# A change to a kernel

A Trainium2 kernel in raw Bass. Each change is traced through the code before it is run; then its result is given, and at the end why.

## The inputs

From the reference program:

~~~python
D_MODEL = 2048
BATCH = 1
SEQ = 256
DEPTH = 1
D_MIX = D_MODEL
D_FOURIER = D_MIX // 2
N_FOURIER_GROUPS = 4
FOURIER_GROUP = D_FOURIER // N_FOURIER_GROUPS
D_MLSTM = D_MIX - D_FOURIER
N_MLSTM_HEADS = 4
HEAD_V = D_MLSTM // N_MLSTM_HEADS
HEAD_QK = HEAD_V // 2
D_QK = N_MLSTM_HEADS * HEAD_QK
N_GATES = 4 * N_MLSTM_HEADS
D_IN = D_FOURIER + 2 * D_QK + 2 * D_MLSTM + N_GATES
CHUNK = 64
D_FF = 5632
CONV_W = 3
N_MOD = 6
EPS = 1e-6
M_INIT = -1e30
SSM_WIDTH = 1024
SSM_GROUP = 16
SSM_GROUPS = SSM_WIDTH // SSM_GROUP
SSM_STATE = 64
DT_MIN = 1e-3
DT_MAX = 1e-1
N_HEADS = 16
N_KV = 4
HEADS_PER_KV = N_HEADS // N_KV
HEAD_DIM = 64
CMP_LEN = 32
CMP_STRIDE = 16
CMP_HID = 256
SEL_BLOCK = 64
N_SEL = 16
WINDOW = 512
Q_BLOCK = 128
SEL_FORCE = 1e4
NEG_INF = -1e30
N_BUCKETS = 32
MAX_DIST = 1024
Q_COLS = N_HEADS * HEAD_DIM
KV_COLS = N_KV * HEAD_DIM
NSA_GATE_COLS = 3 * N_HEADS
IN_COLS = SSM_WIDTH + Q_COLS + 6 * KV_COLS + NSA_GATE_COLS + 2 * D_MODEL
def setup_inputs(seed=0):
    out = dict(first_inputs(seed))
    for name, value in second_inputs(seed + 1).items():
        if name != "x":
            out[name + "_2"] = value
    return out
def setup_inputs(seed=0):
    import zlib
    import numpy as np
    out = dict(_drawn_inputs(seed))
    spreads = {}
    factors = {'norm1_w': 6.776,
     'mlstm_norm_w': 8.0,
     'norm2_w': 7.417,
     'b_conv': 7.484,
     'ssm_a_re_2': 200.0,
     'cmp_pos_2': 6.415,
     'ffn2_post_g_2': 3.473,
     'ssm_a_im_2': 31.44,
     'ssm_log_dt_2': 33.72,
     'ssm_b_re_2': 43.624,
     'ssm_b_im_2': 43.52,
     'ssm_c_re_2': 43.784,
     'ssm_c_im_2': 43.64}
    for name, (base, spread) in spreads.items():
        noise = np.random.default_rng([zlib.crc32(name.encode()), seed]).standard_normal(out[name].shape)
        drawn = base * np.exp(spread * noise) if base else spread * noise
        out[name] = jnp.asarray(drawn.astype(out[name].dtype))
    for name, factor in factors.items():
        out[name] = (out[name] * factor).astype(out[name].dtype)
    return out
~~~

## The kernel

This version passes the check below. Parts that the changes do not touch are left out, as marked.

~~~python
import math
from contextlib import ExitStack
import numpy as np
import concourse.bass as bass
from concourse import mybir
F32 = mybir.dt.float32
F32R = mybir.dt.float32r
ACT = mybir.ActivationFunctionType
ALU = mybir.AluOpType
AX = mybir.AxisListType
ds = bass.ds
P = 128
T = 256
# ... lines 14 to 61 left out
def build(nc, I, out):
    plan = stream_plan()
    ctx = ExitStack()
    def sem(name):
        return ctx.enter_context(nc.semaphore(name))
# ... lines 67 to 69 left out
        at = here[0] if at is None else at
# ... lines 71 to 81 left out
    OV = here[0]
    hid_hi = sb("hid_hi", 24 * T, F32R)
    hid_lo = sb("hid_lo", 24 * T, F32R)
    FN = here[0]
    f_nat = sb("f_nat", MT * D)
    RB = here[0]
    row = sb("row", D)
# ... lines 89 to 95 left out
    TT = here[0]
# ... lines 97 to 137 left out
    pt2 = sb("pt2", 28 * T, at=OV)
# ... lines 139 to 177 left out
    bt = sb("bt", 2 * 512, at=OV + 36864)
    cc = sb("cc", 2 * 4 * P, at=OV + 40960)
    cw = sb("cw", 2 * 512, at=OV + 45056)
    trig = sb("trig", 512, at=FN)
    sine = sb("sine", 2 * 512, at=FN + 2048)
    cosine = sb("cosine", 2 * 512, at=FN + 6144)
    rot_r = sb("rot_r", 512, at=FN + 10240)
    rot_i = sb("rot_i", 512, at=FN + 12288)
    ct = sb("ct", 4 * P, at=FN + 14336)
    backs = sb("backs", 4 * 512, at=RB)
    z_r = sb("z_r", 512, at=TT)
    z_i = sb("z_i", 512, at=TT + 2048)
# ... lines 190 to 193 left out
    ps = ctx.enter_context(nc.psum_tensor("ps", [P, 8 * 512], F32))
# ... lines 195 to 208 left out
    names = """const_in tab_in tab_ready raw_turned cols_made c_in csilu_made mod_made x_in
# ... lines 210 to 222 left out
        cc_made rot_made xs_made sg_in glu_a glu_e glu_r wo_sum wo_hi mixed_made
        """.split()
    S = {n: sem(n) for n in names}
# ... lines 226 to 232 left out
    def bank(b, a=0, n=512, parts=P):
        return ps[0:parts, b * 512 + a:b * 512 + a + n]
    def chunk(t, k, m=None):
        t, at = (t[0], 2 * k * T + t[1]) if isinstance(t, tuple) else (t, k * T)
        return t[:, at:at + T] if m is None else t[:, at + m * P:at + (m + 1) * P]
# ... lines 238 to 297 left out
        def tiles(w, off=0):
# ... lines 299 to 363 left out
    def _(pool):
# ... lines 365 to 415 left out
        def spread_row(src, at=0):
# ... lines 417 to 479 left out
        def spread_b(c):
            if c:
                pool.wait_ge(S["bt_made"], 2 * c)
            for v in range(2):
                for jj in range(4):
                    for g in range(2):
                        at = v * 512 + jj * P + 32 * jj + 16 * g
                        last = pool.tensor_copy(bn[64 * g:64 * g + 64, at:at + 16],
                                                bc[64 * g:64 * g + 64, v * 512 + (4 * c + jj) * 16:v * 512 + (4 * c + jj + 1) * 16])
# ... lines 489 to 492 left out
        for pr in range(16):
# ... lines 494 to 498 left out
            for k, (w, z) in enumerate(((cosine, z_r), (sine, z_i), (cosine, z_i), (sine, z_r))):
# ... lines 500 to 535 left out
    def rows_cols(half, m, n=0, width=HALF, swapped=False):
        at = m * HALF + n * 512
        return ps[:, ds(2048 - half * 2048 + at if swapped else half * 2048 + at, width)]
# ... lines 539 to 543 left out
    def pair_banks(pb, s):
        return ps[:, (pb + 2 * s) * 512:(pb + 2 * s + 2) * 512].rearrange("p (a v t) -> p a v t", v=2, t=T)
# ... lines 546 to 587 left out
        last = chunks - 2
# ... lines 589 to 624 left out
    def gate_rows(pe, n, b, wg):
        for k in range(KC):
            wh, wl = (w[:, k * n:(k + 1) * n] for w in wg)
            pe.matmul(bank(b, 0, T, n), wh, chunk(xt_hi, k), start=k == 0, stop=False)
            pe.matmul(bank(b, 0, T, n), wh, chunk(xt_lo, k), start=False, stop=False)
            last = pe.matmul(bank(b, 0, T, n), wl, chunk(xt_hi, k), start=False, stop=k == KC - 1)
# ... lines 631 to 640 left out
    def _(act):
# ... lines 642 to 691 left out
        def scaled_hi(n, g, gain):
            act.wait_ge(S["norm_turned"], 8 * n + g + 1)
            for k in range(2):
                c = 2 * g + k
                last = act.activation(chunk(xt_hi, c), bank(turn_bank(n, g), k * T, T), ACT.Copy,
# ... lines 697 to 897 left out
        def waves(pr):
# ... lines 899 to 902 left out
            link.then(act.activation(sine[:, at], trig[:, :], ACT.Sin, scale=6.283185))
            link.then(act.activation(trig[:, :], trig[:, :], ACT.Abs))
            act.activation(cosine[:, at], trig[:, :], ACT.Sin, scale=-6.283185,
                           bias=par[:, 16 * ST:16 * ST + 1]).then_inc(S["cos_made"], 1)
        def take_b(pr):
# ... lines 908 to 910 left out
            act.activation(bt[:, pr % 2 * 512:(pr % 2 + 1) * 512], bank(4), ACT.Copy).then_inc(S["bt_copied"], 1)
        def finish_y(c):
# ... lines 913 to 915 left out
            act.activation(chunk(ps_hi, c), v, ACT.Copy).then_inc(S["y_hi"], 1)
        def tile_out(t):
            act.wait_ge(split_used, plan["in2"][1] + t + 3)
            src = bank(TILE_BANK[t % 3], 0, T)
            if t < 28:
                last = act.activation(chunk(pt2, t), src, ACT.Copy, scale=DH ** -0.5 if 8 <= t < 16 else 1.0)
            else:
                if t >= 32:
                    act.wait_ge(sg_sent[t % 4], 16 * ((t - 28) // 4))
                last = act.activation(chunk(sg_out, t % 4), src, ACT.Sigmoid)
            last.then_inc(S["tile_copied"], 1)
        def send_gate(t):
            act.wait_ge(S["tile_copied"], 20 + t + 1)
            act.dma_start(sg_dram[t - 28], chunk(sg_out, t % 4)).then_inc(sg_sent[t % 4], 16)
# ... lines 930 to 1063 left out
    def _(dve):
# ... lines 1065 to 1109 left out
        def scaled_lo(n, g, gain):
            dve.wait_ge(S["norm_hi"], 8 * n + g + 1)
            for k in range(2):
                c = 2 * g + k
                last = dve.scalar_tensor_tensor(out=chunk(xt_lo, c), in0=bank(turn_bank(n, g), k * T, T),
                                                scalar=cols[:, gain + c:gain + c + 1], in1=chunk(xt_hi, c).bitcast(F32),
# ... lines 1116 to 1207 left out
        def ffn(n, boundary, after, scaled=nothing, rs_ready=nothing):
# ... lines 1209 to 1358 left out
        two = lambda a: a.rearrange("h (d t) -> h d t", d=2)
        for u in range(16):
# ... lines 1361 to 1370 left out
            elif u == 6:
                dve.wait_ge(S["gt_made"], 1)
                dve.wait_ge(S["const_in"], 32)
                for k in range(4):
                    last = dve.tensor_scalar(grow[:, k * T:(k + 1) * T], ps[0:4, 2560 + k * T:2560 + (k + 1) * T],
# ... lines 1376 to 1577 left out
                    take_post(e, 0)
                elif u == 14:
                    weigh_post(e, 0, n_rows)
            return after
        ffn(0, enter_ffn0, after_ffn0)
        ffn(1, enter_ffn1, after_post(4, 4, "down11"), scaled_ffn1, take_ffn1)
        pc = lambda i: par[:, i * ST:(i + 1) * ST]
        a_im = cols[:, C_AIM:C_AIM + ST]
        tt = lambda o, a, b, op: dve.tensor_tensor(o, a, b, op)
        def rates():
            link.then(dve.memset(par[:, 16 * ST:16 * ST + 1], math.pi / 2))
            link.then(dve.tensor_scalar(pc(1), cols[:, C_ARE:C_ARE + ST], -1e-4, None, ALU.min))
            dve.wait_ge(S["p_act"], 1)
            dve.tensor_tensor(pc(2), pc(1), pc(0), ALU.mult).then_inc(S["p_dve"], 1)
            tt(pc(8), pc(1), pc(1), ALU.mult)
            tt(pc(9), a_im, a_im, ALU.mult)
            link.then(tt(pc(3), a_im, pc(0), ALU.mult))
            c1 = 6.28125
            c2 = math.floor((TWO_PI - c1) * 2 ** 20) / 2 ** 20
            c3 = TWO_PI - c1 - c2
            tt(pc(8), pc(8), pc(9), ALU.add)
            link.then(dve.tensor_scalar(pc(10), pc(3), 1 / TWO_PI, ROUND, ALU.mult, ALU.add))
            link.then(dve.tensor_scalar(pc(10), pc(10), ROUND, None, ALU.subtract))
            for c in (c1, c2, c3):
                link.then(dve.scalar_tensor_tensor(out=pc(3), in0=pc(10), scalar=-c, in1=pc(3), op0=ALU.mult, op1=ALU.add))
            link.then(dve.tensor_scalar(pc(5), pc(3), 1 / TWO_PI, 0.5, ALU.mult, ALU.min))
            dve.tensor_scalar(pc(5), pc(5), -0.5, None, ALU.max).then_inc(S["p_dve"], 1)
            dve.reciprocal(pc(9), pc(8))
        def drives():
            dve.wait_ge(S["p_act"], 3)
            link.then(dve.tensor_scalar(pc(7), pc(7), -1.0, 1.0, ALU.mult, ALU.add))
            tt(pc(6), pc(6), pc(4), ALU.mult)
            link.then(tt(pc(7), pc(7), pc(4), ALU.mult))
            link.then(dve.tensor_scalar(pc(7), pc(7), -1.0, None, ALU.add))
            tt(pc(10), pc(7), pc(1), ALU.mult)
            tt(pc(11), pc(6), a_im, ALU.mult)
            tt(pc(12), pc(6), pc(1), ALU.mult)
            link.then(tt(pc(13), pc(7), a_im, ALU.mult))
            tt(pc(10), pc(10), pc(11), ALU.add)
            link.then(tt(pc(12), pc(12), pc(13), ALU.subtract))
            tt(pc(14), pc(10), pc(9), ALU.mult)
            link.then(tt(pc(15), pc(12), pc(9), ALU.mult))
        def angle(pr):
            if pr:
                dve.wait_ge(S["cos_made"], pr)
            for e in range(2):
                last = dve.tensor_scalar(trig[:, e * T:(e + 1) * T], trow[:, :],
                                         pc(5)[:, 2 * pr + e:2 * pr + e + 1], ROUND, ALU.mult, ALU.add)
            link.then(last)
            link.then(dve.tensor_scalar(trig[:, :], trig[:, :], ROUND, None, ALU.subtract))
            for e in range(2):
                part = slice(e * T, (e + 1) * T)
                last = dve.scalar_tensor_tensor(out=trig[:, part], in0=trow[:, :],
                                                scalar=pc(5)[:, 2 * pr + e:2 * pr + e + 1],
                                                in1=trig[:, part], op0=ALU.mult, op1=ALU.subtract)
            last.then_inc(S["ang_made"], 1)
        def make_c(c):
            dve.wait_ge(S["cc_made"], c + 1)
            if c:
                dve.wait_ge(S["y_made"], 2 * c)
            cr, ci = bank(5, 0, P), bank(5, P, P)
            f = [pc(14 + v)[:, 4 * c:4 * c + 4].unsqueeze(2).to_broadcast([P, 4, 32]) for v in range(2)]
            b3 = lambda a: a.rearrange("p (j n) -> p j n", n=32)
            t = [ct[:, k * P:(k + 1) * P] for k in range(4)]
            for o, a, b in ((0, cr, 0), (1, ci, 1), (2, cr, 1), (3, ci, 0)):
                last = tt(b3(t[o]), b3(a), f[b], ALU.mult)
            link.then(last)
            tt(t[0], t[0], t[1], ALU.subtract)
            link.then(tt(t[2], t[2], t[3], ALU.add))
            for k, (a, sign) in enumerate(((t[0], 1.0), (t[2], -1.0))):
                for jj in range(4):
                    at = k * 512 + jj * P + jj * 32
                    last = dve.scalar_tensor_tensor(out=cw[:, at:at + 32], in0=a[:, jj * 32:(jj + 1) * 32], scalar=sign,
                                                    in1=cmask[:, :], op0=ALU.mult, op1=ALU.mult)
            last.then_inc(S["cw_made"], 1)
            dve.wait_ge(S["cw_made"], c + 1)
        def turn_in(pr):
            at = slice(pr % 2 * 512, (pr % 2 + 1) * 512)
            dve.wait_ge(S["bu_made"], pr + 1)
            dve.wait_ge(S["cos_made"], pr + 1)
            if pr:
                dve.wait_ge(S["scan_made"], pr)
                dve.wait_ge(S["back_made"], pr)
            tt(rot_r[:, :], bank(2), cosine[:, at], ALU.mult)
            tt(z_r[:, :], bank(3), sine[:, at], ALU.mult)
            tt(rot_i[:, :], bank(3), cosine[:, at], ALU.mult)
            tt(z_i[:, :], bank(2), sine[:, at], ALU.mult).then_inc(S["rot_made"], 1)
        def scans(pr):
            dve.wait_ge(S["rot_made"], pr + 1)
            tt(rot_r[:, :], rot_r[:, :], z_r[:, :], ALU.add)
            link.then(tt(rot_i[:, :], rot_i[:, :], z_i[:, :], ALU.subtract))
            for src, dst in ((rot_r, z_r), (rot_i, z_i)):
                for e in range(2):
                    j = 2 * pr + e
                    last = dve.tensor_tensor_scan(dst[:, e * T:(e + 1) * T], pc(4)[:, j:j + 1].to_broadcast([P, T]),
                                                  src[:, e * T:(e + 1) * T], 0.0, ALU.mult, ALU.add)
            last.then_inc(S["scan_made"], 1)
        def sum_y(c):
            dve.wait_ge(S["y_made"], 2 * c + 2)
            if c >= 2:
                dve.wait_ge(S["y_lo"], c - 1)
            dve.scalar_tensor_tensor(out=hval[:, c % 2 * T:(c % 2 + 1) * T], in0=chunk(pt2, c),
                                     scalar=cols[:, C_SD + c:C_SD + c + 1], in1=bank(7, 0, T),
                                     op0=ALU.mult, op1=ALU.add).then_inc(S["y_sum"], 1)
        def rest_y(c):
            dve.wait_ge(S["y_hi"], c + 1)
            rest(chunk(ps_lo, c), hval[:, c % 2 * T:(c % 2 + 1) * T], chunk(ps_hi, c), S["y_lo"])
        def swap_keys(br):
            src = pt2[:, (20 + 4 * br) * T:(22 + 4 * br) * T]
            dve.tensor_copy(swp[0:64, br * 512:(br + 1) * 512], src[64:128, :])
            dve.tensor_copy(swp[64:128, br * 512:(br + 1) * 512], src[0:64, :]).then_inc(S["swapped"], 1)
        def blocks(x):
            raw = (raw_k, raw_v)[x]
            for g in range(NKV):
                src = pt2[g % 2 * 64:g % 2 * 64 + 64, (16 + 2 * x + g // 2) * T:(17 + 2 * x + g // 2) * T]
                tok = src.rearrange("p (i l two) -> p two l i", l=8, two=2)
                pos = pos_t[g % 2 * 64:g % 2 * 64 + 64, :].rearrange("p (l two) -> p two l", two=2)
                for two in range(2):
                    dst = raw[two * 64:two * 64 + 64, :].rearrange("p (l c) -> p l c", c=60)
                    for lh in range(2):
                        last = dve.tensor_tensor(
                            dst[:, 8 * lh:8 * lh + 8, 15 * g:15 * g + 15], tok[:, two, :, lh:lh + 15],
                            pos[:, two, 8 * lh:8 * lh + 8].unsqueeze(2).to_broadcast([64, 8, 15]), ALU.add)
            last.then_inc(S["raw_made"], 1)
        for t in range(60):
            if t == 0:
                split("in2", 0, 0, 0)
                post_tail(4, 4, 0.5, "down11")
                for q in range(4):
                    new_x(4, q)
                dve.sem_inc(S["x_made"], 1)
                split("in2", 0, 0, 1)
                total(5, 2, 2)
                mean_square()
                norm_scale(5)
                for g in range(8):
                    scaled_lo(3, g, C_MP)
            elif t < 28 and t > 1:
                split("in2", 0, 0, t)
            elif t >= 28:
                split("gg", 0, 0, t - 28)
            if t == 0:
                continue
            if t == 1:
                dve.wait_ge(S["wg_split_hi"], 2)
                dve.tensor_tensor(wg2_lo[:, :], wg_raw[:, :], wg2_hi[:, :].bitcast(F32), ALU.subtract).then_inc(S["wg_split"], 1)
            elif t == 3:
                rates()
                dve.wait_ge(S["pos_made"], 1)
                dve.tensor_copy(pos_t[:, :], bank(5, 0, 32)).then_inc(S["pos_copied"], 1)
            elif t == 5:
                drives()
                link.then(dve.memset(cw[:, :], 0.0))
            elif t == 6:
                dve.wait_ge(S["s5_in"], 16 * N_S5)
                angle(0)
                copy_gate_rows(dve, 48, 7, 1)
            elif t == 7:
                angle(1)
            elif t == 57:
                dve.wait_ge(S["tile_copied"], 48)
                dve.wait_ge(S["bn_made"], 8)
                for br in range(2):
                    swap_keys(br)
            for s in range(16):
                at = slot_start(s)
                if t == at + 1:
                    turn_in(s)
                elif t == at + 2:
                    scans(s)
# ... lines 1748 to 1914 left out
    def _(pe):
        pe.sem_inc(split_used, 2)
        def wide_steps(dst, at, ks):
            for k in ks:
                wh, wl = (w[:, at + k * P:at + (k + 1) * P] for w in (w_hi, w_lo))
                if k == KC - 1:
                    pe.matmul(dst[:, T:2 * T], wl, chunk(xt_hi, k), start=False, stop=False)
                    last = pe.matmul(dst, wh, both(k), start=False, stop=True)
                else:
                    pe.matmul(dst, wh, both(k), start=k == 0, stop=False)
                    last = pe.matmul(dst[:, T:2 * T], wl, chunk(xt_hi, k), start=False, stop=False)
# ... lines 1926 to 1929 left out
        def tile_unit(name, per_body, i, u, dst, xh=xt_hi, xl=xt_lo, k0=0, n=KC, w0=0, waits=True, done=True,
# ... lines 1931 to 1934 left out
            for k in range(n):
# ... lines 1936 to 1938 left out
                pe.matmul(dst, wh, chunk(xh, k0 + k), start=start and k == 0, stop=False)
                pe.matmul(dst, wh, chunk(xl, k0 + k), start=False, stop=False)
                last = pe.matmul(dst, wl, chunk(xh, k0 + k), start=False, stop=stop and k == n - 1)
# ... lines 1942 to 1944 left out
        def pair_tile(split_index, tile, dst, xh, xl, b):
            pe.wait_ge(split_made, split_index + 1)
            at = b * UNIT + tile * P
            for k in range(8):
                wh, wl = (w[:, at + k * T:at + k * T + P] for w in (w_hi, w_lo))
                pe.matmul(dst, wh, chunk(xh, k), start=k == 0, stop=False)
                pe.matmul(dst, wh, chunk(xl, k), start=False, stop=False)
                last = pe.matmul(dst, wl, chunk(xh, k), start=False, stop=k == 7)
            if tile:
                last.then_inc(split_used, 1)
        def rows_half(name, per_half, half, u0, split0, xh=xt_hi, xl=xt_lo, swapped=False, hid_base=None,
                      units=None, ready=None, quarters=False, after=nothing):
            for c in units or range(per_half):
# ... lines 1958 to 1963 left out
                if quarters and c == per_half - 1:
                    for n in range(2):
                        for kk in range(2):
                            k, at = 2 * c + kk, u % 2 * UNIT + kk * HALF + n * 512
                            wh, wl = (w[:, at:at + 512] for w in (w_hi, w_lo))
                            for m in range(MT):
                                dst = rows_cols(half, m, n, 512)
                                pe.matmul(dst, chunk(xh, k, m), wh, start=False, stop=False)
                                pe.matmul(dst, chunk(xh, k, m), wl, start=False, stop=False)
                                last = pe.matmul(dst, chunk(xl, k, m), wh, start=False, stop=kk == 1)
                        last.then_inc(split_used if n else S["quarter"], 1)
                    continue
                for kk in range(2):
                    k = 2 * c + kk
                    for m in range(MT):
                        a, b = chunk(xh, k, m), chunk(xl, k, m)
# ... lines 1980 to 2033 left out
        def narrow_part(name, u, dst, ks, norm_index, done=False):
            pe.wait_ge(split_made, plan[name][1] + u + 1)
            for k in ks:
# ... lines 2037 to 2040 left out
                pe.matmul(dst, wh, chunk(xt_hi, k), start=k == 0, stop=False)
                pe.matmul(dst, wh, chunk(xt_lo, k), start=False, stop=False)
                last = pe.matmul(dst, wl, chunk(xt_hi, k), start=False, stop=k == KC - 1)
# ... lines 2044 to 2110 left out
        def weigh_unit(b, weight, unit, start, stop):
            for j in range(4):
                part = unit[j // 2] if isinstance(unit, tuple) else unit[:, j // 2 * HALF:(j // 2 + 1) * HALF]
                last = pe.matmul(ps[32 * j:32 * j + 32, b * 512:(b + 1) * 512], weight.to_broadcast([P, 32]),
# ... lines 2115 to 2169 left out
        for k in range(4):
            for m in range(MT):
                last = pe.transpose(ps[0:4, 2560 + k * T + m * P:2560 + k * T + (m + 1) * P],
# ... lines 2173 to 2198 left out
        def four1(g):
            if g >= 2:
                pe.wait_ge(S["four1_copied"], g - 1)
            for m in range(MT):
                for k in range(2):
                    last = pe.matmul(bank(g % 2, m * T, T), chunk(projt, 2 * g + k, m),
# ... lines 2205 to 2216 left out
                four1(g + 1)
            scale_units((0, 3, 6, 8)[g], (3, 3, 2, 2)[g])
            pe.wait_ge(S["four1_copied"], g + 1)
            for c in range(2):
                for v, (at, n) in enumerate(((0, P + 1), (P + 1, P - 1))):
                    for m in range(MT):
                        a = m * 512 + v * T + c * P
                        last = pe.matmul(bank(4 + g, c * T + at, n), four[:, a:a + P],
                                         dft2[:, m * T + at:m * T + at + n], start=m == 0, stop=m == 1)
            last.then_inc(S["four2"], 1)
            if g == 0:
                turn_sum(3, 0, 0, 4)
        pe.wait_ge(S["mod_made"], 4)
        pe.wait_ge(S["const_in"], 32)
        def scores(h):
            if h:
                pe.wait_ge(S["arg_made"], h)
            pe.matmul(bank(3), sel1[:, h * P:(h + 1) * P], rows1[:, 1024:1536], start=True,
                      stop=True).then_inc(S["bcast_made"], 1)
            for s in range(2):
                last = pe.matmul(bank(4 + h % 2, s * T, T), chunk(projt, 12 + h, s), chunk(projt, 8 + h),
                                 start=True, stop=True)
            last.then_inc(S["score_made"], 1)
        scores(0)
        for h in range(HEADS1):
            if h < HEADS1 - 1:
                scores(h + 1)
                scale_units(10 + 2 * h, 2)
            pe.wait_ge(S["pt_made"], h + 1)
            if h:
                pe.wait_ge(S["num_taken"], h)
            for d in range(2):
                for m in range(MT):
                    keys = [s for s in range(2) if (s <= m if d == 0 else s >= m)]
                    for s in keys:
                        x = 2 * d + s
                        last = pe.matmul(bank(NUM[2 * d + m], 0, 257), pt1[:, x * T + m * P:x * T + (m + 1) * P],
                                         v_one[:, s * 1028 + h * 257:s * 1028 + (h + 1) * 257],
                                         start=s == keys[0], stop=s == keys[-1])
            last.then_inc(S["num_made"], 1)
        turn_sum(2, 0, 1, 5)
        pe.wait_ge(S["mod_made"], 5)
        pe.wait_ge(S["num_taken"], 4)
        at_out1 = plan["out1"][1]
        rows_half("out1", 8, 0, 0, at_out1, units=range(2), ready=S["mix_lo"])
        pe.wait_ge(S["h_done"], 1)
        for g in range(4):
            for k in range(2):
                for m in range(MT):
                    c = 2 * g + k
                    last = pe.transpose(bank(4 + g, k * T + m * P, P),
                                        h_nat[:, m * 1024 + c * P:m * 1024 + (c + 1) * P], ident[:, :])
            last.then_inc(S["ym_turned"], 1)
        rows_half("out1", 8, 0, 0, at_out1, units=range(2, 8), ready=S["mix_lo"])
        rows_half("out1", 8, 1, 8, at_out1 + 8, quarters=True)
        norm(1)
        ffn(0)
        ffn(1)
        norm(3)
        def bring(pr):
            c = pr // 2
            if pr % 2:
                if c:
                    pe.wait_ge(S["cw_made"], c)
                else:
                    pe.wait_ge(S["pos_copied"], 1)
                pe.wait_ge(S["s5_in"], 16 * (N_S5 if c < 4 else N_S5 + 4))
                for v in range(2):
                    at = (v * 4 + c % 4) * P
                    last = pe.transpose(bank(5, v * P, P), cc[:, at:at + P], ident[:, :])
                last.then_inc(S["cc_made"], 1)
            pe.wait_ge(S["bn_made"], c + 1)
            if pr:
                pe.wait_ge(S["bt_copied"], pr)
            for v in range(2):
                for e in range(2):
                    at = v * 512 + (2 * (pr % 2) + e) * P
                    last = pe.transpose(bank(4, (2 * v + e) * P, P), bn[:, at:at + P], ident[:, :])
            last.then_inc(S["bt_made"], 1)
        def drive(pr):
# ... lines 2297 to 2306 stand in the diff
            if pr % 2 == 0:
                pe.wait_ge(S["cw_made"], c + 1)
                if c:
                    pe.wait_ge(S["y_sum"], c)
# ... lines 2311 to 2323 stand in the diff
            if t == 0:
                first_two(narrow_part, "in2", [bank(b, 0, T) for b in TILE_BANK[:2]], 3, 4)
            elif t < 28 and t > 1:
                tile_unit("in2", 0, 0, t, bank(TILE_BANK[t % 3], 0, T))
            elif t >= 28:
                tile_unit("gg", 0, 0, t - 28, bank(TILE_BANK[t % 3], 0, T))
            if t == 1:
                pe.wait_ge(S["small_in"], 16 * N_SMALL)
                pe.transpose(bank(5, 0, 32), pos2[:, :], ident[0:32, 0:32]).then_inc(S["pos_made"], 1)
            elif t == 4:
                pe.wait_ge(S["wg_split"], 2)
                gate_rows(pe, 48, 7, (wg2_hi, wg2_lo))
            elif t == 5:
                bring(0)
            elif t == 6:
                bring(1)
            elif t == 7:
                drive(0)
                gate_turn(pe, 48, 7, 1)
            elif t == 58:
                for br in range(2):
                    if br:
                        pe.wait_ge(S["cw_made"], 8)
                    else:
                        pe.wait_ge(S["bt_copied"], 16)
                    for st in range(2):
                        for c in range(2):
                            last = pe.transpose(bank(4 + br, st * T + c * P, P), chunk(pt2, 22 + 4 * br + c, st), ident[:, :])
                    last.then_inc(S["vt_made"], 1)
            for s in range(17):
                at = slot_start(s)
                if t == at and s:
                    read(s - 1)
                elif t == at + 1 and s < 15:
                    drive(s + 1)
                elif t == at + 2 and s < 14:
                    bring(s + 2)
        mix = plan["mix"][1]
        def compress(x):
            pe.wait_ge(S["raw_made"], x + 1)
            pe.wait_ge(S["vn_copied"], x + 1)
            raw = (raw_k, raw_v)[x]
            for u in range(2):
                pe.wait_ge(landed[u], 16 * (plan["mix"][0] // SLOTS + x + 1))
                for k in range(8):
                    kk = 8 * u + k
                    last = pe.matmul(bank(4 + x, 0, T, 60), raw[:, kk * 60:(kk + 1) * 60],
                                     stage[:, u * UNIT + k * T:u * UNIT + (k + 1) * T],
                                     start=kk == 0, stop=kk == 15)
                last.then_inc(direct_used, 1)
        def glu_tile(g, tile):
            if tile == 0:
                if g == 0:
                    pe.wait_ge(S["y_lo"], 8)
                    pe.wait_ge(S["tile_copied"], 80)
                elif g == 1:
                    pe.wait_ge(S["y_sum"], 8)
                else:
                    pe.wait_ge(S["glu_e" if g % 2 else "glu_a"], g // 2)
            pair_tile(mix + g, tile, bank(6 + g % 2, tile * T, T), ps_hi, ps_lo, g % 2)
        def glu(g):
            for tile in range(2):
                glu_tile(g, tile)
        def turn_hidden(x):
            pe.wait_ge(S["hn_gelu"], x + 1)
            for c in range(2):
                last = pe.transpose(bank(x, c * 60, 60), hid_n[:, x * T + c * P:x * T + (c + 1) * P], ident[0:60, 0:60])
            last.then_inc(S["ht_made"], 1)
        compress(0)
        glu(0)
        glu(1)
        compress(1)
        turn_hidden(0)
        glu(2)
        turn_hidden(1)
        glu(3)
        pe.wait_ge(S["ht_copied"], 2)
        for c in range(2):
            pe.matmul(bank(2, 0, 60), w2[:, c * P:(c + 1) * P], hid_t[:, c * 60:(c + 1) * 60], start=c == 0, stop=c == 1)
        for g in range(NKV):
# ... lines 2404 to 2409 left out
        for m in range(MT):
            for h in range(NH):
                half = slice(h % 2 * 64, h % 2 * 64 + 64)
                q = pt2[half, (8 + h // 2) * T + m * P:(8 + h // 2) * T + (m + 1) * P]
# ... lines 2414 to 2444 left out
        def key_tile(br, h):
            g = h // 4
            if g % 2 == h % 2:
                return pt2, 20 + 4 * br + g // 2
# ... lines 2449 to 2451 left out
        for i in range(2 * NH + 2):
            if i < 2 * NH:
# ... lines 2454 to 2460 left out
                for m in range(MT):
                    n = (m + 1) * P
                    last = pe.matmul(bank(i % 2, m * P, n), pt2[half, (8 + h // 2) * T + m * P:(8 + h // 2) * T + (m + 1) * P],
# ... lines 2464 to 2565 left out
    I = {}
    for name, a in arrays.items():
        I[name] = nc.dram_tensor(f"in_{name}", a.shape, mybir.dt.from_np(a.dtype), kind="ExternalInput").ap()
# ... lines 2569 to 2580 left out
~~~

## The check

Each version is built for the chip and then run in the instruction-level simulator with its race detector on. The run must end, and the outputs must be finite and agree with the reference within bounds. A version can fail by a data race, a semaphore race, a deadlock, NaN or inf, wrong values, a read of memory that it has not written, or a refusal by the build. The simulator fills memory that was never written with NaN and refuses most reads of bytes that still belong to an earlier tile.

## Change 1, to the kernel above

~~~diff
--- before.py
+++ after.py
@@ -2297,10 +2297,12 @@
             pe.wait_ge(S["bt_copied"], pr + 1)
             if pr:
                 pe.wait_ge(S["rot_made"], pr)
-            for v in range(2):
+            for d in range(2):
                 for e in range(2):
+                    v, r = (d + e) % 2, 64 * (pr % 2) + 32 * e
                     at = pr % 2 * 512 + (2 * v + e) * P
-                    last = pe.matmul(bank(2 + v, e * T, T), bt[:, at:at + P], chunk(pt2, pr // 2), start=True, stop=True)
+                    last = pe.matmul(bank(2 + v, e * T, T), bt[r:r + 32, at:at + P], chunk(pt2, pr // 2)[r:r + 32, :],
+                                     start=True, stop=True)
             last.then_inc(S["bu_made"], 1)
         def read(pr):
             c = pr // 2
@@ -2311,13 +2313,13 @@
                 else:
                     pe.wait_ge(S["g_copied"], 2)
             pe.wait_ge(S["xs_made"], pr + 1)
-            for e in range(2):
-                jj = 2 * (pr % 2) + e
-                for k in range(2):
-                    at = k * 512 + jj * P
-                    last = pe.matmul(bank(7, 0, T), cw[:, at:at + P],
+            for k in range(2):
+                for e in range(2):
+                    jj = 2 * (pr % 2) + e
+                    at = k * 512 + jj * P + 32 * jj
+                    last = pe.matmul(ps[32 * jj:32 * jj + 32, 7 * 512:7 * 512 + T], cw[:, at:at + 32],
                                      backs[:, 2 * k * 512 + e * T:2 * k * 512 + (e + 1) * T],
-                                     start=pr % 2 + e + k == 0, stop=pr % 2 + e + k == 3)
+                                     start=k == 0, stop=k == 1)
             last.then_inc(S["y_made"], 1)
         for t in range(60):
             pe.wait_ge(S["tile_copied"], 20 + t - 2)
~~~

### Trace

1. The diff, hunk by hunk.
 - `drive`, loops: order changes from v outer, e inner to d outer, e inner, with `v, r = (d + e) % 2, 64 * (pr % 2) + 32 * e`. Touches PSUM banks 2 and 3.
 - `drive`, operands: `bt[r:r + 32, at:at + P]` and `chunk(pt2, pr // 2)[r:r + 32, :]`, so K falls from 128 to 32. `bu_made` stays on the last matmul.
 - `read`, loops: k outer, e inner; `at` gains `32 * jj`.
 - `read`, operands: lhsT becomes 32 columns of `cw`; the output becomes partitions 32jj..32jj+31 of bank 7; `start=k == 0, stop=k == 1`. `y_made` stays on the last matmul.

2. Do the 32 rows kept in `drive` hold all of B? `spread_b` writes `bn[64 * g:64 * g + 64, at:at + 16]` with `at = v * 512 + jj * P + 32 * jj + 16 * g`. Inside block jj the filled columns are 32jj..32jj+31. `bring` transposes block `2 * (pr % 2) + e`, which is jj, into bank 4 at `(2 * v + e) * P`. The filled columns become partitions 32jj..32jj+31. For pr=0: e=0 gives r=0, e=1 gives r=32. For pr=1: 64 and 96. For pr=15: 64 and 96. In each case r = 32jj. The dropped rows are the columns outside the diagonal; their zero fill is in lines left out, but the block form requires it. No contribution is lost.

3. Does `at` in `drive` still name the right `bt` block? `act.activation(bt[:, pr % 2 * 512:(pr % 2 + 1) * 512], bank(4), ...)` keeps bank 4's order, and `at = pr % 2 * 512 + (2 * v + e) * P` uses the same v and e. The four trips for pr=0 are:
 - M1: d=0, e=0, v=0: bank 2, columns 0..255, rows 0..31.
 - M2: d=0, e=1, v=1: bank 3, columns 256..511, rows 32..63.
 - M3: d=1, e=0, v=1: bank 3, columns 0..255, rows 0..31.
 - M4: d=1, e=1, v=0: bank 2, columns 256..511, rows 32..63.
 All four (v, e) pairs occur once, so values and coverage are right.

4. Are the operands legal? Both inputs start at the same partition, 0, 32, 64 or 96, and M is 128. The Trainium skill's TensorE page allows a row tile to start at each of those. Each output is 256 fp32 columns inside one bank. Both operands are SBUF. This closes with `bt[r:r + 32, ...]` beside `chunk(...)[r:r + 32, :]`.

5. Does `start=True` twice in one bank destroy data? Bank 3 gets M2 at columns 256..511, then M3 at 0..255. `start` clears bits and leaves the other columns' data. Neither half accumulates afterwards, so the values survive. The old form also had two independent halves.

6. Can writes from two row tiles meet in one bank? Before the change every `drive` matmul occupied all 128 rows, so two could not run side by side. Now M2 is row tile 32 into bank 3 and M3 is row tile 0 into bank 3, on the same 128 output partitions, with nothing between them. The Trainium skill's PSUM page says that different row tiles may not access one bank at the same time and that software must synchronise them; the collision raises a hardware error even with disjoint columns.

7. Does the loop order keep M2 and M3 apart? M1 and M2 go to different banks, so that first pair is safe. M3 shares rows 0..31 with M1, but not with M2. M1 starts first and M2 some 4 ns later, by the row-packing measurements. M3 becomes free to stream when M1 has released rows 0..31, while M2's last columns are still coming out into bank 3. Ordered completion of matmuls does not forbid this overlap: it says M2 ends before M3 ends, not before M3 begins to write. M3 has no `wait_ge`, and no full-height matmul lies between. For pr=1 the same pair is rows 96..127 then rows 64..95, bank 3. At pr=15 it repeats. The suspicion stays open as an unordered PSUM bank access.

8. M4 against M1, both bank 2: M4 shares rows 32..63 with M2, which began after M1. M4 therefore begins after M2 has streamed, and M1 is earlier still. This pair is kept apart in practice, unlike M2 and M3.

9. Is bank 2 or 3 still being read when `drive` starts? `pe.wait_ge(S["rot_made"], pr)` covers `turn_in(pr - 1)`, whose last product increments `rot_made`. For the consumer, `bu_made` is on M4; matmuls complete in order, so M1 to M3 are complete when it fires. `turn_in` waits `bu_made` at pr+1. That closes.

10. Are the 32 `cw` columns in `read` the filled ones? `make_c` writes `cw[:, at:at + 32]` at `k * 512 + jj * P + jj * 32`. `read` now uses the same address. For pr=0, k=0: columns 0 and 160; for pr=1, k=1: 512+256+64=832 and 512+384+96=992. Each matches, and the rest of each block is from `memset(cw[:, :], 0.0)`. Originally column m of the block went to partition m, so these columns landed at 32jj..32jj+31, which is the new destination. Right values.

11. Do the accumulation groups in bank 7 disturb each other? For even pr, jj=0 and 1 open with k=0, then both accumulate at k=1. The skill's PSUM page clears bits per bank and 32-partition quadrant, so the groups in different quadrants are independent. For odd pr the same holds for jj=2 and 3. The two reads fill all 128 partitions before `sum_y` waits `y_made` at 2c+2.

12. May the column tiles share bank 7? K is 128 for all four, so no row-tile difference exists, and column tiles with disjoint partitions are allowed at once. The passing `weigh_unit` writes `ps[32 * j:32 * j + 32, ...]` likewise, though the closure rests on the column-tile rule.

13. Reuse of bank 7 and `cw`: an even pr waits `y_sum` at c before its first write. The odd read follows on PE and touches quadrants 2 and 3, which `sum_y(c-1)` finished before that wait. `make_c(c)` waits `y_made` at 2c before rewriting `cw`. Two increments per c remain, so counts are unchanged and no deadlock arises.

14. Weighing: addresses, values, counts and the `read` half all close. The one open fault is M2 against M3 in bank 3, present in each of the 16 `drive` calls and met first at `drive(0)`. The staggered v shows care for the first pair. Whether the detector examines row tiles on one engine is the remaining doubt. The forecast is a PSUM bank conflict between the two matmuls, with a clean run as the alternative.

Verdict before the run: it fails with a data race (chance of passing: 44 in 100).

### Result

The version failed with a data race.

~~~text
PsumBankConflict: PSUM bank conflict (core 0): PE WRITE(ps) and the earlier PE WRITE(ps) both use PSUM bank 3, partitions 0-31, and nothing orders them: the earlier instruction is PE instruction #10310 and engine PE is only synchronized with PE instructions through #10206. PSUM collision: two Tensor Engine matmuls from different row tiles (stationary operands at SBUF partitions 32 and 0, tiling mode 32x128) write the same PSUM bank quadrant (partitions 0-127 and 0-127) without ordering. The PE array runs different row tiles of one tiling mode concurrently; on trn2 this is NRT error 1004 (PSUM_COLLISION) at 4 or more fp32 columns per matmul and silently wrong sums at 1-2 columns.
Prior Instruction I-13439 :  PE Matmult out=[dt.float32@ps_set+1792:[[4096, 128], [1, 256]]] in=[dt.float32@pt2_112_set+229376:[[7168, 32], [1, 256]], dt.float32@bt_151_set+33152:[[1024, 32], [1, 128]]] start_tensor_calc=True stop_tensor_calc=True tile_size=(32, 128) tile_position=(32, 0) 
Current Instruction I-13440 :  PE Matmult out=[dt.float32@ps_set+1536:[[4096, 128], [1, 256]]] in=[dt.float32@pt2_112_set:[[7168, 32], [1, 256]], dt.float32@bt_151_set+256:[[1024, 32], [1, 128]]] start_tensor_calc=True stop_tensor_calc=True tile_size=(32, 128) tile_position=(0, 0) 
~~~

## Trying a fix

Steps 6 and 7 found it: I-13439, row tile 32, writes ps_set+1792 and I-13440, row tile 0, writes ps_set+1536, both bank 3. Each row tile needs its own bank; choosing the bank by `e` keeps them concurrent, and `turn_in` must read that layout.

~~~diff
--- before.py
+++ after.py
@@ -1659,8 +1659,10 @@
                 dve.wait_ge(S["scan_made"], pr)
                 dve.wait_ge(S["back_made"], pr)
-            tt(rot_r[:, :], bank(2), cosine[:, at], ALU.mult)
-            tt(z_r[:, :], bank(3), sine[:, at], ALU.mult)
-            tt(rot_i[:, :], bank(3), cosine[:, at], ALU.mult)
-            tt(z_i[:, :], bank(2), sine[:, at], ALU.mult).then_inc(S["rot_made"], 1)
+            bu = ps[:, 1024:2048].rearrange("p (e v t) -> p v e t", v=2, t=T)
+            halves = lambda a: a.rearrange("p (e t) -> p e t", t=T)
+            tt(halves(rot_r[:, :]), bu[:, 0, :, :], halves(cosine[:, at]), ALU.mult)
+            tt(halves(z_r[:, :]), bu[:, 1, :, :], halves(sine[:, at]), ALU.mult)
+            tt(halves(rot_i[:, :]), bu[:, 1, :, :], halves(cosine[:, at]), ALU.mult)
+            tt(halves(z_i[:, :]), bu[:, 0, :, :], halves(sine[:, at]), ALU.mult).then_inc(S["rot_made"], 1)
         def scans(pr):
             dve.wait_ge(S["rot_made"], pr + 1)
@@ -2298,9 +2300,9 @@
             if pr:
                 pe.wait_ge(S["rot_made"], pr)
-            for d in range(2):
+            for v in range(2):
                 for e in range(2):
-                    v, r = (d + e) % 2, 64 * (pr % 2) + 32 * e
+                    r = 64 * (pr % 2) + 32 * e
                     at = pr % 2 * 512 + (2 * v + e) * P
-                    last = pe.matmul(bank(2 + v, e * T, T), bt[r:r + 32, at:at + P], chunk(pt2, pr // 2)[r:r + 32, :],
+                    last = pe.matmul(bank(2 + e, v * T, T), bt[r:r + 32, at:at + P], chunk(pt2, pr // 2)[r:r + 32, :],
                                      start=True, stop=True)
             last.then_inc(S["bu_made"], 1)
~~~

Within one `drive`, bank 2 now receives only row tile r for e=0 and bank 3 only that for e=1. The next call's other row tiles wait for `rot_made`, which follows `bu_made`. `turn_in` gathers the two e halves of each v across both banks, so SBUF layouts and counts stay. The risks are an unseen reader of the old bank layout, the strided two-bank view, and a hidden fault in `read`; its column tiles share all rows, so success is likely. Chance of passing: 86 in 100.

The patched version passed the check.

The run confirms the layout by `e`: the order of the matmuls, the gathered reads in `turn_in` and the values passed together, though not on a chip. The patch cures the fault and adds no wait. Row tiles in different banks may still overlap; the alternation of `v` and the choice of bank by `v` are given up. The `read` hunk passed along with the rest and was not tested alone. The passing run reported no other place that needs the same mending.

## Why change 1 failed

The rule is in the Trainium skill's PSUM page: different row tiles may not write one bank at once, and software must order them. Before the change each `drive` matmul spanned all 128 rows, so `drive` had no second row tile.

A chip is exposed too: the skill's page reports error 1004 for such writes at 4 or more fp32 columns, and these have 256.

The trace in hindsight. The forecast was right, by the right cause. Steps 6 and 7 decided it.

Step 8 closes a pair that is not closed, in "This pair is kept apart in practice". M1 (row tile 0) and M4 (row tile 32) both write bank 2 with no wait between them. Its argument rests on when M2's rows come free, which may hold in time but is not a synchronisation; by the test in the message, nothing orders this pair either. Step 14's "The one open fault" is therefore false: the open pairs are two per call. The patched version has neither, since each bank gets one row tile per call.

The result settles step 14's doubt: the detector does compare row tiles on PE. Step 2 rested on left-out lines for the zero fill.

To carry over. When a full-height matmul is cut into row tiles, such as K=32, list for each PSUM bank the row tiles that write it with nothing ordering them. Give each row tile its own bank, or make the later write wait for the earlier one to complete. Alternating banks in issue order can still leave different tiles in one bank.
